# A change to a kernel

A Trainium2 kernel in raw Bass. Each change is traced through the code before it is run; then its result is given, and at the end why.

## The inputs

From the reference program:

~~~python
D_MODEL = 1024
BATCH = 1
SEQ = 1024
DEPTH = 1
CHUNK = 64
N_META = 16
Q_BLOCK = 128
NEG_INF = -1e30
RMS_EPS = 1e-6
ROPE_BASE = 10000.0
MLA_HEADS = 8
MLA_Q_LORA = 256
MLA_KV_LORA = 128
MLA_NOPE = 64
MLA_ROPE = 32
MLA_V = 64
DSA_HEADS = 8
DSA_HEAD_DIM = 64
IDX_HEADS = 8
IDX_DIM = 64
K_SEL_MAX = 256
REL_BUCKETS = 32
REL_MAX_DIST = 128
N_GROUPS = 4
EXPERTS_PER_GROUP = 8
N_EXPERTS = N_GROUPS * EXPERTS_PER_GROUP
TOP_K_EXPERTS = 2
D_EXPERT = 256
MOE_BLOCK = 128
IN_SPLITS = (
    MLA_Q_LORA,
    MLA_KV_LORA,
    MLA_ROPE,
    DSA_HEADS * DSA_HEAD_DIM,
    DSA_HEADS * DSA_HEAD_DIM,
    DSA_HEADS * DSA_HEAD_DIM,
    IDX_HEADS * IDX_DIM,
    IDX_DIM,
    IDX_HEADS,
    D_MODEL,
    D_MODEL,
)
IN_COLS = (MLA_Q_LORA + MLA_KV_LORA + MLA_ROPE + 3 * DSA_HEADS * DSA_HEAD_DIM
           + IDX_HEADS * IDX_DIM + IDX_DIM + IDX_HEADS + 2 * D_MODEL)
kernel_name = "hybrid_mla_dsa_hmoe_chunk_causal"
_drawn_inputs = setup_inputs
def setup_inputs(seed: int = 0) -> dict:
    key = jax.random.key(seed)
    ks = jax.random.split(key, 24)
    f32 = jnp.float32
    nrm = lambda k, shape, fan: jax.random.normal(k, shape, f32) * (fan ** -0.5)
    gain = lambda k, shape: 1.0 + 0.05 * jax.random.normal(k, shape, f32)
    H_A_OUT = MLA_HEADS * MLA_V
    H_B_OUT = DSA_HEADS * DSA_HEAD_DIM
    return {
        "x": jax.random.normal(ks[0], (BATCH, SEQ, D_MODEL), f32),
        "meta_tokens": jax.random.normal(ks[1], (N_META, D_MODEL), f32),
        "norm_mix_g": gain(ks[2], (DEPTH, D_MODEL)),
        "w_in": nrm(ks[3], (DEPTH, D_MODEL, IN_COLS), D_MODEL),
        "mla_cq_norm_g": gain(ks[4], (DEPTH, MLA_Q_LORA)),
        "mla_ckv_norm_g": gain(ks[5], (DEPTH, MLA_KV_LORA)),
        "w_mla_uq": nrm(ks[6], (DEPTH, MLA_Q_LORA, MLA_HEADS * (MLA_NOPE + MLA_ROPE)), MLA_Q_LORA),
        "w_mla_ukv": nrm(ks[7], (DEPTH, MLA_KV_LORA, MLA_HEADS * (MLA_NOPE + MLA_V)), MLA_KV_LORA),
        "w_branch_a": nrm(ks[8], (DEPTH, H_A_OUT, D_MODEL), H_A_OUT),
        "w_branch_b": nrm(ks[9], (DEPTH, H_B_OUT, D_MODEL), H_B_OUT),
        "w_out": nrm(ks[10], (DEPTH, D_MODEL, D_MODEL), D_MODEL),
        "rel_bias": 0.5 * jax.random.normal(ks[11], (REL_BUCKETS, DSA_HEADS), f32),
        "norm_ffn_g": gain(ks[12], (DEPTH, D_MODEL)),
        "w_router_group": nrm(ks[13], (DEPTH, D_MODEL, N_GROUPS), D_MODEL),
        "b_router_group": 0.01 * jax.random.normal(ks[14], (DEPTH, N_GROUPS), f32),
        "w_router_expert": nrm(ks[15], (DEPTH, D_MODEL, N_EXPERTS), D_MODEL),
        "b_router_expert": 0.01 * jax.random.normal(ks[16], (DEPTH, N_EXPERTS), f32),
        "w_exp_gate": nrm(ks[17], (DEPTH, N_EXPERTS, D_MODEL, D_EXPERT), D_MODEL),
        "w_exp_up": nrm(ks[18], (DEPTH, N_EXPERTS, D_MODEL, D_EXPERT), D_MODEL),
        "w_exp_down": nrm(ks[19], (DEPTH, N_EXPERTS, D_EXPERT, D_MODEL), D_EXPERT),
        "norm_final_g": gain(ks[20], (D_MODEL,)),
    }
def setup_inputs(seed=0):
    import zlib
    import numpy as np
    out = dict(_drawn_inputs(seed))
    spreads = {}
    factors = {'mla_cq_norm_g': 3.721,
     'mla_ckv_norm_g': 3.914,
     'b_router_group': 13.826,
     'b_router_expert': 13.754,
     'rel_bias': 3.605}
    for name, (base, spread) in spreads.items():
        noise = np.random.default_rng([zlib.crc32(name.encode()), seed]).standard_normal(out[name].shape)
        drawn = base * np.exp(spread * noise) if base else spread * noise
        out[name] = __import__('jax').numpy.asarray(drawn.astype(out[name].dtype))
    for name, factor in factors.items():
        out[name] = (out[name] * factor).astype(out[name].dtype)
    return out
~~~

## The kernel

This version passes the check below. Parts that the changes do not touch are left out, as marked.

~~~python
from contextlib import ExitStack
import numpy as np
import concourse.bass as bass
from concourse import mybir
ALU = mybir.AluOpType
ACT = mybir.ActivationFunctionType
AX = mybir.AxisListType
F32 = mybir.dt.float32
F32R = mybir.dt.float32r
BF16 = mybir.dt.bfloat16
I32 = mybir.dt.int32
P = 128
D = 1024
# ... lines 14 to 25 left out
NG, EPG, NE, FE = 4, 8, 32, 256
# ... lines 27 to 47 left out
    half = ROPE // 2
    inv = np.float32(10000.0) ** (-np.arange(half, dtype=np.float32) / np.float32(half))
    ang = np.arange(L, dtype=np.float32)[:, None] * inv[None, :].astype(np.float32)
    for at, table in ((K_COS, np.cos(ang)), (K_SIN, np.sin(ang))):
# ... lines 52 to 64 left out
def hybrid_layer(nc, a, out):
    ctx = ExitStack()
    with ctx:
        base = (nc.sbuf_base if isinstance(nc.sbuf_base, int) else nc.sbuf_base()) + 31 & ~31
        def at(name, shape, dt, off):
            return nc.alloc_sbuf_tensor_at(name, shape, dt, offset=base + off)
# ... lines 71 to 90 left out
        ps = ctx.enter_context(nc.psum_tensor("ps", [P, 8, 512], F32))
# ... lines 92 to 107 left out
        R_H, R_Q, R_K, R_V = 12288, 12288 + 33280, 12288 + 33280 + 32768, 12288 + 2 * 33280 + 32768
# ... lines 109 to 135 left out
        R_OT = small[0]
# ... lines 137 to 189 left out
        first = 1
# ... lines 191 to 273 left out
        with block() as blk:
            @blk.sync
            def _(sp):
# ... lines 277 to 287 left out
                sp.dma_start(gmixb[:, :], a["norm_mix_g"].to_broadcast([P, D])).then_inc(s_gb, 16)
# ... lines 289 to 488 left out
            def kv_copy(copy, u, n, done):
                kind, i, part = kv_jobs[n]
                bank = ps[:, 4 + n % 4, :]
                if kind == "k":
                    lo, hi = THIRD[part]
                    copy(KTa[0:NOPE, i + u, lo:hi], bank[NOPE * u:NOPE * (u + 1), 0:hi - lo]).then_inc(done, 1)
                elif n % 2 == u:
                    r = min(P, L - P * i)
                    copy(Va[0:r, i, :], bank[0:r, :]).then_inc(done, 1)
            @blk.scalar
            def _(act):
                def lead(p):
# ... lines 501 to 503 left out
                    act.copy(g_lead[p % 2][:, :, :], g_raw[p % 2][:, :, :]).then_inc(s_wh, 1)
                def rows_lead(b):
                    r = rows[b]
                    for half in range(2):
# ... lines 508 to 510 left out
                        act.copy(hHi[:, 4 * half:4 * half + 4, cols[b]:cols[b] + r], src).then_inc(s_hh, 1)
                def idx_out(n):
# ... lines 513 to 519 left out
                    else:
                        lo, hi = thirds[part]
                        act.copy(wiT[64:72, lo:hi], bank[64:72, 0:hi - lo]).then_inc(s_wp, 1)
                        for u in range(2):
                            act.copy(KiHi[64 * u:64 * (u + 1), lo:hi], bank[0:64, 0:hi - lo]).then_inc(s_ie, 1)
                def job_out(q, n):
# ... lines 526 to 534 left out
                    elif kind == "k":
                        act.copy(dst, src).then_inc(s_ge, 1)
                    else:
                        act.copy(stage[n % 4][0:hi - lo, 0:256], ps[0:hi - lo, item_bank(q), 0:256]).then_inc(s_ge, 1)
                    if n == first_job[p] + 1 and 3 <= p < NP - 1:
                        lead(p + 1)
                def latents_out(q, b):
# ... lines 542 to 546 left out
                    act.copy(lrn[b % 2][0:r, :], bank[:, 0:LR]).then_inc(s_lsq, 1)
# ... lines 548 to 552 left out
                    else:
                        act.copy(ss[0:r, 2 * b:2 * b + 1], con[0:r, 0:1]).then_inc(s_lsq, 1)
# ... lines 555 to 559 left out
                def latent_rows_out(q, b):
                    r, bank = rows[b], ps[:, item_bank(q), :]
                    act.wait_ge(s_gj, q + 1)
                    if b < NB:
                        for k in range(2):
                            act.activation(cqT[:, k, P * b:P * (b + 1)], bank[:, P * k:P * (k + 1)], ACT.Copy,
                                           scale=gcq[:, k:k + 1]).then_inc(s_lc, 1)
                    act.activation(ckvT[:, cols[b]:cols[b] + r], bank[:, 256:256 + r], ACT.Copy,
                                   scale=gckv[:, 0:1]).then_inc(s_lc, 1)
                    act.copy(krT[NOPE:QKD, cols[b]:cols[b] + r], bank[NOPE:QKD, 384:384 + r]).then_inc(s_ge, 1)
                for b in range(9):
# ... lines 571 to 575 left out
                    if b == 0:
                        act.wait_ge(s_relp, 3)
                        act.copy(relf[:, :], flat[0:H, 4 * 512:4 * 512 + REL]).then_inc(s_relc, 1)
# ... lines 579 to 588 left out
                act.copy(kw_lead[:, :, :], kw_raw[:, :, :]).then_inc(s_kwh, 1)
# ... lines 590 to 606 left out
                for q in range(EARLY, NI):
                    kind, n = items[q]
                    if kind == "job":
                        job_out(q, n)
                        if n == EARLY + 1:
                            act.wait_ge(s_lrw, 16)
                            act.copy(lr_lead[:, :, :], lr_raw[:, :, :]).then_inc(s_lrh, 1)
# ... lines 614 to 618 left out
                for k in range(2):
                    act.copy(KH[k][NOPE:QKD, :], krT[NOPE:QKD, :]).then_inc(s_h0, 1)
# ... lines 621 to 627 left out
                for n in range(len(kv_jobs)):
                    act.wait_ge(s_kv, n + 1)
                    kv_copy(act.copy, 0, n, s_kva)
                    if n == 2:
                        act.wait_ge(s_qea, NB)
                        act.copy(q_lead[0][0:QKD, :], QTa[0:QKD, 0, :]).then_inc(s_h0, 1)
                    if n == 4:
                        act.wait_ge(s_kva, 3)
                        act.copy(KH[0][0:NOPE, :], KTa[0:NOPE, 0, :]).then_inc(s_h0, 1)
            @blk.gpsimd
            def _(pool):
                def rest(p):
                    pool.wait_ge(s_wh, p + 1)
                    pool.tensor_tensor(g_rest[p % 2][:, :, :], g_raw[p % 2][:, :, :],
                                       g_lead[p % 2][:, :, :].bitcast(F32), ALU.subtract).then_inc(s_wl, 1)
# ... lines 643 to 690 left out
                pool.tensor_tensor(kw_rest[:, :, :], kw_raw[:, :, :], kw_lead[:, :, :].bitcast(F32),
                                   ALU.subtract).then_inc(s_kwl, 1)
                rest(4)
                pool.wait_ge(s_lrh, 1)
                pool.tensor_tensor(lr_rest[:, :, :], lr_raw[:, :, :], lr_lead[:, :, :].bitcast(F32),
                                   ALU.subtract).then_inc(s_lrl, 1)
# ... lines 697 to 707 left out
            def _(dve):
                def rows_rest(b):
                    r = rows[b]
                    for half in range(2):
# ... lines 712 to 715 left out
                        dve.tensor_tensor(hLo[:, own[0], own[1]], src, hHi[:, own[0], own[1]].bitcast(F32),
                                          ALU.subtract).then_inc(s_hl, 1)
                def rest(p):
                    dve.wait_ge(s_wh, p + 1)
                    dve.tensor_tensor(g_rest[p % 2][:, :, :], g_raw[p % 2][:, :, :],
                                      g_lead[p % 2][:, :, :].bitcast(F32), ALU.subtract).then_inc(s_wl, 1)
# ... lines 722 to 741 left out
                for n, (kind, p, t, part) in enumerate(idx_jobs):
                    bank = ps[:, 4 + n % 4, :]
                    dve.wait_ge(s_ie, 2 * (n + 1))
                    if kind == "q":
                        for u in range(2):
                            c, j = slice(512 * part, 512 * (part + 1)), 4 * p + 2 * t + u
                            lead = Qi2[64 * u:64 * (u + 1), j, c].bitcast(F32)
                            dve.tensor_tensor(Qi2[64 * (1 - u):64 * (2 - u), j, c],
                                              bank[64 * u:64 * (u + 1), :], lead, ALU.subtract).then_inc(s_il, 1)
                    else:
                        lo, hi = thirds[part]
                        for u in range(2):
                            dve.tensor_tensor(KiLo[64 * u:64 * (u + 1), lo:hi], bank[0:64, 0:hi - lo],
                                              KiHi[0:64, lo:hi].bitcast(F32), ALU.subtract).then_inc(s_il, 1)
# ... lines 756 to 837 left out
                for k in range(2):
                    dve.tensor_tensor(KL[k][NOPE:QKD, :], krT[NOPE:QKD, :], KH[k][NOPE:QKD, :].bitcast(F32),
                                      ALU.subtract).then_inc(s_h1, 1)
# ... lines 841 to 859 left out
                for n in range(len(kv_jobs)):
                    dve.wait_ge(s_kv, n + 1)
                    kv_copy(dve.tensor_copy, 1, n, s_kvd)
                    if n == 4:
                        dve.wait_ge(s_h0, 3)
                        dve.tensor_tensor(q_rest[0][0:QKD, :], QTa[0:QKD, 0, :], q_lead[0][0:QKD, :].bitcast(F32),
                                          ALU.subtract).then_inc(s_h1, 1)
                    if n == 7:
                        dve.wait_ge(s_h0, 4)
                        dve.tensor_tensor(KL[0][0:NOPE, :], KTa[0:NOPE, 0, :], KH[0][0:NOPE, :].bitcast(F32),
                                          ALU.subtract).then_inc(s_h1, 1)
# ... lines 871 to 892 left out
        s_qr, s_kr, s_vd, s_tb = ([sem(f"s_{nm}{k}") for k in range(2)] for nm in ("qr", "kr", "vd", "tb"))
# ... lines 894 to 912 left out
        for s in range(NSS + 2):
# ... lines 914 to 918 left out
            if s < NSS:
                ahead = {0: 4 * s + 5, 1: 4 * s + 6, 3: 4 * s + 7} if s % 2 == 0 else \
# ... lines 921 to 954 left out
        with block() as blk:
# ... lines 956 to 984 left out
            def _(pe):
# ... lines 986 to 1030 left out
                def turn(k):
                    kind, s, t = turns[k]
                    if kind == "p" and t == 0:
                        pe.wait_ge(s_ex, 4 * s + 4)
                        pe.wait_ge(s_z, 8 if s < 2 * H + 1 else 12)
                    if kind == "q":
                        pe.wait_ge(s_ot, s + 1)
                    if kind == "o":
                        pe.wait_ge(s_om, s + 1)
                    if before_on_bank[k] is not None:
                        emptied(before_on_bank[k])
                    if wide_before[k] is not None:
                        g = wide_before[k]
                        if sparse(g // 4):
                            pe.wait_ge(s_mx, g - 8 * H + 1)
                        else:
                            pe.wait_ge(s_ex, g + 1)
                    bank = bank_of(k)
                    for b in range(low(s, t) // P if kind == "p" else 0, 4):
                        dst = bank[:, P * b:P * (b + 1)]
                        if kind == "p":
                            mm = pe.transpose(dst, px(s, 4 * (s % 2) + b)[:, P * t:P * (t + 1)], ident)
                        elif kind == "q":
                            mm = pe.transpose(dst, oT[s % 2][:, P * b:P * (b + 1)], ident)
                        else:
                            mm = pe.transpose(dst, otok[s % 2][:, P * b:P * (b + 1)], ident)
                    mm.then_inc(s_t, 1)
# ... lines 1058 to 1080 left out
            def _(act):
# ... lines 1082 to 1094 left out
                for k in range(len(turns)):
                    kind, s, t = turns[k]
                    if kind == "p":
# ... lines 1098 to 1101 left out
                        act.copy(pH[n % RING][:, lo:512], bank_of(k)[:, lo:512]).then_inc(s_ld, 1)
                    for before in pv_after[k]:
# ... lines 1104 to 1109 left out
                        act.copy(oT[done % 2][:, :], ps[:, 7, :]).then_inc(s_ot, 1)
                    if kind == "o":
                        act.wait_ge(s_t, k + 1)
                        to, j = (ObT, s // 4 - 4) if sparse(s) else (OaT, s // 4)
                        act.copy(to[:, j, 512 * (s % 2):512 * (s % 2 + 1)], bank_of(k)).then_inc(s_oe, 1)
# ... lines 1115 to 1117 left out
            def _(dve):
# ... lines 1119 to 1150 left out
                for k in range(len(turns)):
# ... lines 1152 to 1154 left out
                    if kind == "p":
# ... lines 1156 to 1163 left out
                        dve.tensor_tensor(pL[n % RING][:, lo:512], bank_of(k)[:, lo:512],
                                          pH[n % RING][:, lo:512].bitcast(F32), ALU.subtract).then_inc(s_rs, 1)
# ... lines 1166 to 1174 left out
            def _(pool):
# ... lines 1176 to 1186 left out
                def values(hh):
# ... lines 1188 to 1198 left out
                    pool.tensor_tensor(to[:, 0:8, VD:2 * VD], raw[:, 0:8, :], to[:, 0:8, 0:VD].bitcast(F32),
                                       ALU.subtract).then_inc(s_vr, 1)
                    pool.tensor_tensor(to[0:META, 8, VD:2 * VD], raw[0:META, 8, :], to[0:META, 8, 0:VD].bitcast(F32),
                                       ALU.subtract).then_inc(s_vr, 1)
                def queries(hh):
                    k = hh % 2
                    if hh < H:
                        pool.tensor_copy(q_lead[k][0:QKD, :], QTa[0:QKD, hh, :]).then_inc(s_hl, 1)
                        pool.wait_ge(s_hl, 2 * hh - 1)
                        pool.tensor_tensor(q_rest[k][0:QKD, :], QTa[0:QKD, hh, :], q_lead[k][0:QKD, :].bitcast(F32),
                                           ALU.subtract).then_inc(s_hr, 1)
                    else:
# ... lines 1211 to 1213 left out
                        pool.tensor_tensor(QS[k][64:128, :], QR[k][64:128, :], QS[k][64:128, :].bitcast(F32),
                                           ALU.subtract).then_inc(s_hr, 1)
                        pool.wait_ge(s_hr, 2 * hh - 1)
                def keys(hh):
# ... lines 1218 to 1225 left out
                    pool.tensor_tensor(KL[k][0:rows_k, :], raw, KH[k][0:rows_k, :].bitcast(F32),
                                       ALU.subtract).then_inc(s_hr, 1)
# ... lines 1228 to 1255 left out
        def wo_leading(act, n):
            half, lo, hi = wo_part[n]
            act.copy(wo_lead[n][:, :, :], wo[half][:, :, lo:hi]).then_inc(s_ow, 1)
        def wo_remainder(dve, n):
            half, lo, hi = wo_part[n]
            dve.wait_ge(s_ow, n + 1)
            dve.tensor_tensor(wo_rest[half][:, :, lo:hi], wo[half][:, :, lo:hi],
                              wo_lead[n][:, :, :].bitcast(F32), ALU.subtract).then_inc(s_ol, 1)
# ... lines 1264 to 1291 left out
        with block() as blk:
            @blk.sync
            def _(sp):
# ... lines 1295 to 1319 left out
                sp.dma_start(gffn[:, :], a["norm_ffn_g"].to_broadcast([P, D])).then_inc(s_gf, 16)
# ... lines 1321 to 1394 left out
            def _(act):
                def weights_lead(m):
# ... lines 1397 to 1400 left out
                    act.copy(wb_lead[m % 2][:, :, :, :], wbr[m // 2 % 2][:, :, :, P * (m % 2):P * (m % 2 + 1)]
                             ).then_inc(s_bh, 1)
                def rows_lead(br, part, k):
                    c = slice(512 * part, 512 * (part + 1))
                    act.copy(o_lead[br][:, k:k + 2, c], (OaT, ObT)[br][:, k:k + 2, c]).then_inc(s_oh, 1)
                def turn(b):
                    act.wait_ge(s_t2, 2 * b + 1)
                    if b >= 2:
                        act.wait_ge(s_rp, b - 1)
                    act.copy(x2T[b % 2][:, 0:4, :], ps[:, 4, :].rearrange("p (k n) -> p k n", k=4)).then_inc(s_t2a, 1)
                def leading(b):
# ... lines 1412 to 1414 left out
                    act.copy(y_lead[b % 2][:, :, :], yT[:, :, P * b:P * (b + 1)]).then_inc(s_yh, 1)
# ... lines 1416 to 1431 left out
                for b in range(NB):
# ... lines 1433 to 1438 left out
                    turn(b)
            @blk.vector
            def _(dve):
                def weights_rest(m):
                    dve.wait_ge(s_bh, m + 1)
                    c = slice(P * (m % 2), P * (m % 2 + 1))
                    dve.tensor_tensor(wb_rest[m // 2 % 2][:, :, :, c], wbr[m // 2 % 2][:, :, :, c],
                                      wb_lead[m % 2][:, :, :, :].bitcast(F32), ALU.subtract).then_inc(s_bl, 1)
                def rows_rest(n):
# ... lines 1448 to 1450 left out
                    dve.tensor_tensor(o_rest[br][:, k:k + 2, c], (OaT, ObT)[br][:, k:k + 2, c],
                                      o_lead[br][:, k:k + 2, c].bitcast(F32), ALU.subtract).then_inc(s_ol2, 1)
# ... lines 1453 to 1462 left out
                def turn(b):
                    dve.wait_ge(s_t2, 2 * b + 2)
                    if b >= 2:
                        dve.wait_ge(s_rp, b - 1)
                    dve.tensor_copy(x2T[b % 2][:, 4:8, :],
                                    ps[:, 5, :].rearrange("p (k n) -> p k n", k=4)).then_inc(s_t2d, 1)
# ... lines 1469 to 1479 left out
                def remainder(b):
# ... lines 1481 to 1483 left out
                    dve.tensor_tensor(y_rest[b % 2][:, :, :], yT[:, :, P * b:P * (b + 1)],
                                      y_lead[b % 2][:, :, :].bitcast(F32), ALU.subtract).then_inc(s_yl, 1)
# ... lines 1486 to 1505 left out
                for b in range(NB):
# ... lines 1507 to 1517 left out
                    turn(b)
# ... lines 1519 to 1521 left out
            def _(pool):
# ... lines 1523 to 1528 left out
                for b in range(NB):
                    pool.wait_ge(s_s2, b + 1)
                    pool.tensor_scalar(var[:, b:b + 1], ss[:, b:b + 1], 1.0 / D, EPS, ALU.mult,
                                       ALU.add).then_inc(s_v2, 1)
                    pool.wait_ge(s_v2, b + 1)
                    pool.tensor_tensor(rstd[:, b:b + 1], var[:, b:b + 1], nhalf[:, b:b + 1],
                                       ALU.pow).then_inc(s_r2, 1)
# ... lines 1536 to 1542 stand in the diff
        wgu=[at(f"wgu{k}", [P, 2, KT, FE], F32, R_K + 24576 * k) for k in range(U)],
        wd=[at(f"wd{k}", [P, 2, D], F32, R_K + 24576 * k + 16384) for k in range(U)],
        iw=a["w_exp_gate"][0].rearrange("e (p k) f -> e p k f", k=KT),
        uw=a["w_exp_up"][0].rearrange("e (p k) f -> e p k f", k=KT),
        dw=a["w_exp_down"][0].rearrange("e (p k) d -> e p k d", k=2),
        WG=[sem(f"m_wg{u}") for u in range(U)],
        WD=[sem(f"m_wd{u}") for u in range(U)],
        end=R_K + 24576 * U)
def load_gate_up(sp, wts, n, u):
    for c, name in enumerate(("iw", "uw")):
        src = wts[name][n] if isinstance(n, int) else wts[name][bass.ds(n, 1)].rearrange("e p k f -> (e p) k f")
        sp.dma_start(wts["wgu"][u][:, c, :, :], src).then_inc(wts["WG"][u], 16)
def load_down(sp, wts, n, u):
    src = wts["dw"][n] if isinstance(n, int) else wts["dw"][bass.ds(n, 1)].rearrange("e p k d -> (e p) k d")
    sp.dma_start(wts["wd"][u][:, :, :], src).then_inc(wts["WD"][u], 16)
def moe_tables(nc, a, at, sem, block, ps, con, rl, upperb, onesb, R_H, R_K, wts, xn2_d, s_xos):
    EARLY, LATE, SMALL = 0, 1, 2
    home = [R_K + 2 * 24576, R_K + 3 * 24576, R_H + 9216]
# ... lines 1561 to 1581 left out
    both = t(EARLY, "r_both", NB, NE, dt=BF16)
# ... lines 1583 to 1606 left out
    keep = R_H
# ... lines 1608 to 1611 left out
    xs = [at(f"xs{k}", [P, D], F32, R_K + 24576 * U + 4096 * k) for k in range(U)]
    w_lead = [at(f"w_lead{k}", [P, 2, 2, FE], F32R, wts["end"] + 16384 + 4096 * k) for k in range(4)]
    s_rt, s_rx, s_rk, s_ab, s_sl, s_tt, s_xz = map(
        sem, ["s_rt", "s_rx", "s_rk", "s_ab", "s_sl", "s_tt", "s_xz"])
    wts["G"] = [sem(f"m_g{u}") for u in range(U)]
    wts["m_wl"] = sem("m_wl")
# ... lines 1618 to 1620 left out
    def loads(sp):
        for u in range(2):
            load_gate_up(sp, wts, u, u)
        for u in range(2):
            load_down(sp, wts, u, u)
        sp.wait_ge(wts["G"][1], 16)
        load_gate_up(sp, wts, 2, 2)
        load_down(sp, wts, 2, 2)
        sp.wait_ge(s_sl, 3)
        load_gate_up(sp, wts, 3, 3)
        load_down(sp, wts, 3, 3)
    def exponents(act):
# ... lines 1633 to 1635 left out
        act.wait_ge(wts["WG"][0], 32)
        for part in range(4):
            act.copy(w_lead[part][:, :, :, :], wts["wgu"][0][:, :, 2 * part:2 * part + 2, :]
                     ).then_inc(wts["m_wl"], 1)
    def gathers(pool):
# ... lines 1641 to 1646 left out
        for u in range(U):
            pool.indirect_dma_start(out=xs[u][:, :], out_offset=None, in_=xn2_d,
                                    in_offset=bass.IndirectOffsetOnAxis(ap=tok_i[:, u:u + 1], axis=0),
                                    bounds_check=T - 1, oob_is_err=False).then_inc(wts["G"][u], 16)
# ... lines 1651 to 1710 left out
    def choose(dve):
# ... lines 1712 to 1739 left out
        dve.tensor_tensor(e4[:, :, :], g, bc(gm[:, :].unsqueeze(2), NB, 4), ALU.subtract).then_inc(s_rx, 1)
        dve.tensor_tensor(dif[:, :], top[:, 1, :], top[:, 0, :], ALU.subtract).then_inc(s_rx, 1)
# ... lines 1742 to 1779 left out
    def weights(dve):
# ... lines 1781 to 1786 left out
        tt(dve, w_lo[:, :], w16, w_hi[:, :].bitcast(F32), ALU.subtract)
        linked(dve)
        for k, w in enumerate((w_hi, w_lo)):
# ... lines 1790 to 1794 left out
    def overflows(dve):
# ... lines 1796 to 1802 left out
        tt(dve, ovb[:, :], cumo[:, :], nov[:, :], ALU.subtract)
# ... lines 1804 to 1820 left out
        for k, w in enumerate((val[:, :], w_hi[:, :].bitcast(F32), w_lo[:, :].bitcast(F32))):
# ... lines 1822 to 1833 left out
        dve.wait_ge(s_sl, 3)
        tokens(dve, ps[:, 7, 0:NOV], slice(NE, NBLK))
        link(dve.tensor_copy(slot_w[:, NE:NBLK], ps[:, 7, NOV:2 * NOV]))
        linked(dve)
        tt(dve, slot_w[:, NE:NBLK], slot_w[:, NE:NBLK], ps[:, 7, 2 * NOV:3 * NOV], ALU.add)
        linked(dve)
    return dict(tok_i=tok_i, dst_i=dst_i, slot_w=slot_w, ov_e=ov_e, xs=xs, w_lead=w_lead, loads=loads,
# ... lines 1841 to 1847 stand in the diff
    ye = [at(f"ye{k}", [P, D], F32, R_H + 9216 + 4096 * k) for k in range(2)]
    xsT = [at(f"xsT{k}", [P, KT, P], F32, R_H + 17408 + 4096 * k) for k in range(2)]
    sg = at("sg", [P, FE], F32, R_H + 25600)
    hm = [at(f"hm{k}", [P, FE], F32, R_H + 26624 + 1024 * k) for k in range(2)]
    hmT = [at(f"hmT{k}", [P, 2, P], F32, R_H + 28672 + 1024 * k) for k in range(2)]
    tk = [at(f"tk{k}", [P, 1], I32, R_H + 704 + 32 * k) for k in range(U)]
    dk = [at(f"dk{k}", [P, 1], I32, R_H + 832 + 32 * k) for k in range(2)]
    wk = [at(f"wk{k}", [P, 1], F32, R_H + 896 + 32 * k) for k in range(2)]
# ... lines 1856 to 1864 stand in the diff
    with block() as blk:
        @blk.sync
        def _(sp):
            tabs["loads"](sp)
            sp.wait_ge(S["m_gp"], 4)
            load_gate_up(sp, wts, U, 0)
            with sp.Fori(1, NE // U - 1) as r:
                for u in range(U):
                    sp.wait_ge(S["m_gp"], r * (4 * U) + (4 * (u + 2) - 4 * U))
                    load_gate_up(sp, wts, r * U + (u + 1), (u + 1) % U)
                    sp.wait_ge(S["m_y"], r * U + (u + 1 - U))
                    load_down(sp, wts, r * U + u, u)
            for u in range(U):
                if u + 1 < U:
                    sp.wait_ge(S["m_gp"], 4 * (NE - 2 * U + u + 2))
                    load_gate_up(sp, wts, NE - U + u + 1, u + 1)
                sp.wait_ge(S["m_y"], NE - 2 * U + u + 1)
                load_down(sp, wts, NE - U + u, u)
        @blk.gpsimd
        def _(pool):
            tabs["gathers"](pool)
            def gather(n, r, u):
# ... lines 1887 to 1890 left out
                pool.sem_inc(S["m_ask"], 1)
# ... lines 1892 to 1894 left out
            def scatter(n, half, u, first):
                if not first:
                    pool.wait_ge(ST[u % 2], half * 16)
                pool.tensor_copy(dk[u % 2][:, :], dst_i[:, bass.ds(n, 1)]).then_inc(S["m_dk"], 1)
                pool.wait_ge(S["m_dk"], n + 1)
                pool.wait_ge(S["m_ya"], n + 1)
                pool.wait_ge(S["m_yd"], n + 1)
                pool.sem_inc(S["m_ask"], 1)
                pool.indirect_dma_start(out=ys_d, out_offset=bass.IndirectOffsetOnAxis(ap=dk[u % 2][:, 0:1], axis=0),
                                        in_=ye[u % 2][:, :], in_offset=None,
                                        bounds_check=2 * T - 1, oob_is_err=False).then_inc(ST[u % 2], 16)
# ... lines 1906 to 1914 left out
            for k in range(2):
                pool.wait_ge(ST[k], 16 * NE // 2)
# ... lines 1917 to 1925 left out
        def gate_up(pe, n, turn_n, u, first):
# ... lines 1927 to 1938 left out
        def hidden_T(pe, n, u, first):
            pe.wait_ge(S["m_h2"], n + 1)
            if not first:
                pe.wait_ge(S["m_ht"], n)
            for k in range(2):
                src = hm[u % 2][:, :].rearrange("p (c k) -> p k c", k=2)[:, k, :]
                mm = pe.transpose(ps[:, 4, P * k:P * (k + 1)], src, ident)
            mm.then_inc(S["m_th"], 1)
        def down(pe, n, turn_n, u, first):
            pe.wait_ge(WD[u], turn_n * 16 + 16)
            pe.wait_ge(S["m_ht"], n + 1)
# ... lines 1950 to 1959 stand in the diff
            def turn(n, r, u, first, up=True, ahead=True):
                if up:
                    gate_up(pe, n + 1, r + (u + 1) // U, (u + 1) % U, first)
                hidden_T(pe, n, u, first)
                if ahead:
                    xpose(pe, n + 2, r + (u + 2) // U, (u + 2) % U, False)
                down(pe, n, r, u, first)
# ... lines 1967 to 1971 left out
            for u in range(U):
                turn(u, 0, u, u == 0)
            with pe.Fori(1, NE // U - 1) as r:
                for u in range(U):
                    turn(r * U + u, r, u, False)
            for u in range(U):
                turn(NE - U + u, NE // U - 1, u, False, u < U - 1, u < U - 2)
        @blk.scalar
        def _(act):
            def lead(n, turn_n, u, part):
                if part == 0:
                    act.wait_ge(WG[u], turn_n * 32 + 32)
                act.wait_ge(S["m_gp"], n * 4 + (part - 3))
                act.copy(w_lead[part][:, :, :, :], wgu[u][:, :, 2 * part:2 * part + 2, :]).then_inc(S["m_wl"], 1)
            def front(n, u, first):
                for half in range(2):
                    act.wait_ge(S["m_tx"], n * 2 + (half + 1))
                    if not first:
                        act.wait_ge(S["m_gp"], n * 4 - 4)
                    act.copy(x_lead[u % 2][:, 4 * half:4 * half + 4, :],
                             ps[:, half, :].rearrange("p (k n) -> p k n", k=4)).then_inc(S["m_xa"], 1)
            def back(n, u, first):
                act.wait_ge(S["m_gp"], n * 4 + 4)
# ... lines 1995 to 2000 stand in the diff
                if not first:
# ... lines 2002 to 2016 stand in the diff
                lead(1, 0, 1, part)
# ... lines 2018 to 2029 stand in the diff
            def rest(n, u, part):
                dve.wait_ge(S["m_wl"], n * 4 + (part + 1))
                dve.tensor_tensor(w_rest[u][:, :, 2 * part:2 * part + 2, :], wgu[u][:, :, 2 * part:2 * part + 2, :],
                                  w_lead[part][:, :, :, :].bitcast(F32), ALU.subtract).then_inc(S["m_wr"], 1)
            def front(n, u):
                for half in range(2):
                    dve.wait_ge(S["m_xa"], n * 2 + (half + 1))
                    c = slice(4 * half, 4 * half + 4)
                    dve.tensor_tensor(x_rest[u % 2][:, c, :], ps[:, half, :].rearrange("p (k n) -> p k n", k=4),
                                      x_lead[u % 2][:, c, :].bitcast(F32), ALU.subtract).then_inc(S["m_xd"], 1)
            def hidden(n, u, first):
                dve.wait_ge(S["m_sg"], n + 1)
                if not first:
                    dve.wait_ge(S["m_th"], n - 1)
                dve.tensor_tensor(hm[u % 2][:, :], sg[:, :], ps[:, 2 + u % 2, 0:FE], ALU.mult).then_inc(S["m_h1"], 1)
                dve.wait_ge(S["m_h1"], n + 1)
                dve.tensor_tensor(hm[u % 2][:, :], hm[u % 2][:, :], ps[:, 2 + u % 2, FE:2 * FE],
                                  ALU.mult).then_inc(S["m_h2"], 1)
            def mid(n, u, first):
                dve.wait_ge(S["m_th"], n + 1)
                if not first:
# ... lines 2051 to 2068 stand in the diff
                mid(n, u, first)
                if ahead:
                    rest(n + 2, (u + 2) % U, 2)
                    front(n + 2, u)
# ... lines 2073 to 2079 stand in the diff
            rest(0, 0, 1)
            front(0, 0)
            rest(0, 0, 2)
            rest(0, 0, 3)
            tabs["slot_weights"](dve)
            tabs["overflows"](dve)
            for part in range(3):
                rest(1, 1, part)
            front(1, 1)
# ... lines 2089 to 2094 stand in the diff
                        rest(2, 2, part)
                    mid(0, 0, True)
                    rest(2, 2, 2)
# ... lines 2098 to 2112 stand in the diff
def overflow(nc, a, at, sem, block, ps, ident, xs, ye, xsT, sg, hm, hmT, tk, dk, wk, wts,
             tok_i, dst_i, slot_w, ov_e, xn2_d, ys_d):
    wgu, wd = wts["wgu"], wts["wd"]
    names = ["o_tk", "o_dk", "o_g", "o_tx", "o_x", "o_gu", "o_sg", "o_h1", "o_h2", "o_th", "o_ht",
             "o_y", "o_ye", "o_st", "o_wk", "o_done",
             "o_ask"]
    S = {n: sem(n) for n in names}
# ... lines 2120 to 2123 left out
    with block() as blk:
        @blk.sync
        def _(sp):
            with any_used(sp), sp.Fori(0, OVF) as b:
                with used(sp, b):
                    e = sp.value_load(ov_e[0:1, bass.ds(b, 1)], min_val=0, max_val=NE - 1)
                    sp.wait_ge(S["o_done"], b + 1)
                    load_gate_up(sp, wts, e, 0)
                    load_down(sp, wts, e, 0)
        @blk.gpsimd
        def _(pool):
            pool.sem_inc(S["o_done"], 1)
            with any_used(pool), pool.Fori(0, OVF) as b:
                with used(pool, b):
# ... lines 2138 to 2147 left out
                    pool.indirect_dma_start(out=ys_d,
                                            out_offset=bass.IndirectOffsetOnAxis(ap=dk[0][:, 0:1], axis=0),
                                            in_=ye[0][:, :], in_offset=None,
# ... lines 2151 to 2154 left out
        def _(pe):
            with any_used(pe), pe.Fori(0, OVF) as b:
                with used(pe, b):
# ... lines 2158 to 2162 left out
                    pe.wait_ge(wts["WG"][0], b * 32 + (NE // U + 1) * 32)
                    pe.wait_ge(wts["WD"][0], b * 16 + (NE // U + 1) * 16)
# ... lines 2165 to 2175 left out
                    for half in range(2):
                        for k in range(2):
                            mm = pe.matmul(ps[:, 5 + half, :], hmT[0][:, k, :],
                                           wd[0][:, k, 512 * half:512 * (half + 1)], start=(k == 0), stop=(k == 1))
# ... lines 2180 to 2187 left out
        def _(dve):
            with any_used(dve), dve.Fori(0, OVF) as b:
                with used(dve, b):
# ... lines 2191 to 2193 left out
                    dve.tensor_copy(wk[0][:, :], slot_w[:, bass.ds(b + NE, 1)]).then_inc(S["o_wk"], 1)
# ... lines 2195 to 2199 left out
                    dve.tensor_copy(hmT[0][:, :, :], ps[:, 4, 0:2 * P].rearrange("p (k n) -> p k n", k=2)
# ... lines 2201 to 2203 left out
                    dve.tensor_scalar(ye[0][:, :], ps[:, 5:7, :].rearrange("p h n -> p (h n)"), wk[0][:, 0:1],
                                      None, ALU.mult).then_inc(S["o_ye"], 1)
def final(nc, a, at, sem, block, h1, nhalf, ys_d, out, R_K, R_H, ss, var, rstd):
    ya = [at(f"fa{b}", [P, D], F32, R_K + 8192 * b) for b in range(NB)]
    yb = [at(f"fb{b}", [P, D], F32, R_K + 8192 * b + 4096) for b in range(NB)]
    gf = at("gfin", [P, D], F32, R_K + 65536)
    sq = at("fsq", [P, D], F32, R_K + 69632)
    fo = [at(f"fo{k}", [P, D], F32, R_K + 73728 + 4096 * k) for k in range(4)]
# ... lines 2212 to 2214 left out
    with block() as blk:
        @blk.sync
        def _(sp):
            for b in range(NB):
                for k, t in enumerate((ya, yb)):
                    sp.dma_start(t[b][:, :], ys_d[T * k + P * b:T * k + P * (b + 1), :]).then_inc(s_ls[b], 16)
                if b == 0:
                    sp.dma_start(gf[:, :], a["norm_final_g"].unsqueeze(0).to_broadcast([P, D])).then_inc(s_g, 16)
# ... lines 2223 to 2236 left out
        def _(pool):
            for b in range(NB):
                pool.wait_ge(s_sq, b + 1)
                pool.tensor_scalar(var[:, b:b + 1], ss[:, b:b + 1], 1.0 / D, EPS, ALU.mult, ALU.add).then_inc(s_v, 1)
# ... lines 2241 to 2276 left out
~~~

## The check

Each version is built for the chip and then run in the instruction-level simulator with its race detector on. The run must end, and the outputs must be finite and agree with the reference within bounds. A version can fail by a data race, a semaphore race, a deadlock, NaN or inf, wrong values, a read of memory that it has not written, or a refusal by the build. The simulator fills memory that was never written with NaN and refuses most reads of bytes that still belong to an earlier tile.

## Change 1, to the kernel above

~~~diff
--- before.py
+++ after.py
@@ -1536,7 +1536,7 @@
         wts = expert_weights(a, at, sem, R_K)
         tabs = moe_tables(nc, a, at, sem, block, ps, con, rl, upperb, onesb, R_H, R_K, wts, xn2_d, s_xos)
         experts(nc, a, at, sem, block, ps, flat, con, h1, nhalf, tabs, xn2_d, ys_d, out, R_H, R_K, ss, var, rstd,
-                wts)
+                wts, R_OT)
 U = 4
 def expert_weights(a, at, sem, R_K):
     return dict(
@@ -1841,7 +1841,7 @@
                 exponents=exponents, gathers=gathers, ranks=ranks, late_products=late_products, choose=choose,
                 weights=weights, overflows=overflows, slot_weights=slot_weights, late_tokens=late_tokens)
 def experts(nc, a, at, sem, block, ps, flat, con, h1, nhalf, tabs, xn2_d, ys_d, out, R_H, R_K, ss, var, rstd,
-            wts):
+            wts, R_OT):
     tok_i, dst_i, slot_w, ov_e = tabs["tok_i"], tabs["dst_i"], tabs["slot_w"], tabs["ov_e"]
     wgu, wd, WG, WD = wts["wgu"], wts["wd"], wts["WG"], wts["WD"]
     xs, w_lead = tabs["xs"], tabs["w_lead"]
@@ -1856,9 +1856,12 @@
     x_rest = [at(f"x_rest{k}", [P, KT, P], F32R, R_H + 1024 + 4096 * k) for k in range(2)]
     x_lead = [at(f"x_lead{k}", [P, KT, P], F32R, R_H + 17408 + 4096 * k) for k in range(2)]
     w_rest = [at(f"w_rest{u}", [P, 2, KT, FE], F32R, R_K + 24576 * u) for u in range(U)]
+    d_rest = [at(f"d_rest{u}", [P, 2, D], F32R, R_K + 24576 * u + 16384) for u in range(U)]
+    d_lead = at("d_lead", [P, 2, 512], F32R, R_OT)
+    h_lead, h_rest = (at(f"h_{nm}", [P, 2, P], F32R, R_H + 30720 + 1024 * k) for k, nm in enumerate(("lead", "rest")))
     ident = con[:, K_ID:K_ID + P]
     names = ["m_tk", "m_tx", "m_xa", "m_xd", "m_gp", "m_wr", "m_sg", "m_h1", "m_h2", "m_th", "m_ht",
-             "m_y", "m_ya", "m_yd", "m_st", "m_dk", "m_wk", "m_ask"]
+             "m_y", "m_ya", "m_yd", "m_st", "m_dk", "m_wk", "m_ask", "m_dl", "m_dr", "m_hl", "m_hr"]
     S = {n: sem(n) for n in names}
     S["m_wl"], G = wts["m_wl"], wts["G"]
     ST = [S["m_st"], sem("m_st1")]
@@ -1950,10 +1953,14 @@
             if not first:
                 pe.wait_ge(S["m_ya"], n)
                 pe.wait_ge(S["m_yd"], n)
-            for half in range(2):
-                for k in range(2):
-                    mm = pe.matmul(ps[:, 5 + half, :], hmT[u % 2][:, k, :], wd[u][:, k, 512 * half:512 * (half + 1)],
-                                   start=(k == 0), stop=(k == 1))
+            for k in range(2):
+                pe.matmul(ps[:, 6, :], hmT[u % 2][:, k, :], wd[u][:, k, 512:1024], start=(k == 0), stop=(k == 1))
+            pe.wait_ge(S["m_dr"], n + 1)
+            pe.wait_ge(S["m_hr"], n + 1)
+            for k in range(2):
+                pe.matmul(ps[:, 5, :], h_lead[:, k, :], d_lead[:, k, :], start=(k == 0), stop=False)
+                pe.matmul(ps[:, 5, :], h_lead[:, k, :], d_rest[u][:, k, 0:512], start=False, stop=False)
+                mm = pe.matmul(ps[:, 5, :], h_rest[:, k, :], d_lead[:, k, :], start=False, stop=(k == 1))
             mm.then_inc(S["m_y"], 1)
         @blk.tensor
         def _(pe):
@@ -1995,6 +2002,12 @@
                 if not first:
                     act.wait_ge(S["m_h2"], n)
                 act.activation(sg[:, :], ps[:, 2 + u % 2, 0:FE], ACT.Sigmoid).then_inc(S["m_sg"], 1)
+            def down_lead(n, turn_n, u):
+                act.wait_ge(WD[u], turn_n * 16 + 16)
+                act.copy(d_lead[:, :, :], wd[u][:, :, 0:512]).then_inc(S["m_dl"], 1)
+            def hidden_lead(n):
+                act.wait_ge(S["m_th"], n + 1)
+                act.copy(h_lead[:, :, :], ps[:, 4, 0:2 * P].rearrange("p (k n) -> p k n", k=2)).then_inc(S["m_hl"], 1)
             def result(n, half, u, first):
                 act.wait_ge(S["m_y"], n + 1)
                 act.wait_ge(S["m_wk"], n + 1)
@@ -2002,15 +2015,19 @@
                     act.wait_ge(ST[u % 2], half * 16)
                 act.activation(ye[u % 2][:, 0:512], ps[:, 5, :], ACT.Copy,
                                scale=wk[u % 2][:, 0:1]).then_inc(S["m_ya"], 1)
+                act.activation(ye[u % 2][:, 512:1024], ps[:, 6, :], ACT.Copy,
+                               scale=wk[u % 2][:, 0:1]).then_inc(S["m_yd"], 1)
             def turn(n, r, u, half, first, early, ahead=True):
                 if ahead:
                     for part in range(3):
                         lead(n + 2, r + (u + 2) // U, (u + 2) % U, part)
+                hidden_lead(n)
                 back(n + 1, u + 1, False)
                 if ahead:
                     front(n + 2, u, False)
                     lead(n + 2, r + (u + 2) // U, (u + 2) % U, 3)
                 result(n, half, u, first)
+                down_lead(n + 1, r + (u + 1) // U, (u + 1) % U)
             tabs["exponents"](act)
             front(0, 0, True)
             for part in range(3):
@@ -2018,12 +2035,14 @@
             front(1, 1, True)
             lead(1, 0, 1, 3)
             back(0, 0, True)
+            down_lead(0, 0, 0)
             for n in range(2):
                 turn(n, 0, n, 0, True, True)
             with act.Fori(0, (NE - 4) // 4) as r:
                 for u in range(4):
                     turn(r * 4 + (u + 2), r + (u + 2) // U, (u + 2) % U, r * 2 + (1 + u // 2), False, False)
-            turn(NE - 2, 0, 0, NE // 2 - 1, False, False, False)
+            turn(NE - 2, NE // U - 1, U - 2, NE // 2 - 1, False, False, False)
+            hidden_lead(NE - 1)
             result(NE - 1, NE // 2 - 1, 1, False)
         @blk.vector
         def _(dve):
@@ -2051,18 +2070,18 @@
                     dve.wait_ge(S["m_y"], n - 1)
                 dve.tensor_copy(hmT[u % 2][:, :, :], ps[:, 4, 0:2 * P].rearrange("p (k n) -> p k n", k=2)
                                 ).then_inc(S["m_ht"], 1)
+                dve.wait_ge(S["m_hl"], n + 1)
+                dve.tensor_tensor(h_rest[:, :, :], ps[:, 4, 0:2 * P].rearrange("p (k n) -> p k n", k=2),
+                                  h_lead[:, :, :].bitcast(F32), ALU.subtract).then_inc(S["m_hr"], 1)
                 if not first:
                     dve.wait_ge(S["m_ya"], n - 1)
                     dve.wait_ge(S["m_yd"], n - 1)
                 dve.tensor_copy(wk[u % 2][:, :], slot_w[:, bass.ds(n, 1)]).then_inc(S["m_wk"], 1)
-            def result(n, half, u, first):
-                dve.wait_ge(S["m_y"], n + 1)
-                dve.wait_ge(S["m_wk"], n + 1)
-                if not first:
-                    dve.wait_ge(ST[u % 2], half * 16)
-                dve.tensor_scalar(ye[u % 2][:, 512:1024], ps[:, 6, :], wk[u % 2][:, 0:1], None,
-                                  ALU.mult).then_inc(S["m_yd"], 1)
-            def turn(n, u, half, first, ahead=True):
+            def down_rest(n, u):
+                dve.wait_ge(S["m_dl"], n + 1)
+                dve.tensor_tensor(d_rest[u][:, :, 0:512], wd[u][:, :, 0:512], d_lead[:, :, :].bitcast(F32),
+                                  ALU.subtract).then_inc(S["m_dr"], 1)
+            def turn(n, u, first, ahead=True):
                 if ahead:
                     for part in range(2):
                         rest(n + 2, (u + 2) % U, part)
@@ -2073,7 +2092,7 @@
                 hidden(n + 1, u + 1, False)
                 if ahead:
                     rest(n + 2, (u + 2) % U, 3)
-                result(n, half, u, first)
+                down_rest(n + 1, (u + 1) % U)
             tabs["choose"](dve)
             tabs["weights"](dve)
             rest(0, 0, 0)
@@ -2089,6 +2108,7 @@
             rest(1, 1, 3)
             tabs["late_tokens"](dve)
             hidden(0, 0, True)
+            down_rest(0, 0)
             for n in range(2):
                 if n == 0:
                     for part in range(2):
@@ -2098,15 +2118,14 @@
                     front(2, 0)
                     hidden(1, 1, True)
                     rest(2, 2, 3)
-                    result(0, 0, 0, True)
+                    down_rest(1, 1)
                 else:
-                    turn(1, 1, 0, True)
+                    turn(1, 1, True)
             with dve.Fori(0, (NE - 4) // 4) as r:
                 for u in range(4):
-                    turn(r * 4 + (u + 2), (u + 2) % U, r * 2 + (1 + u // 2), False)
-            turn(NE - 2, 2, NE // 2 - 1, False, False)
+                    turn(r * 4 + (u + 2), (u + 2) % U, False)
+            turn(NE - 2, 2, False, False)
             mid(NE - 1, 1, False)
-            result(NE - 1, NE // 2 - 1, 1, False)
     overflow(nc, a, at, sem, block, ps, ident, xs, ye, xsT, sg, hm, hmT, tk, dk, wk, wts,
              tok_i, dst_i, slot_w, ov_e, xn2_d, ys_d)
     final(nc, a, at, sem, block, h1, nhalf, ys_d, out, R_K, R_H, ss, var, rstd)
~~~

### Trace

1. The diff, hunk by hunk.
- `experts` gains the argument `R_OT`.
- New tensors: `d_rest[u]` [P,2,D] F32R at `R_K + 24576*u + 16384`; `d_lead` [P,2,512] F32R at `R_OT`; `h_lead`, `h_rest` [P,2,P] F32R at `R_H + 30720` and `+31744`. New semaphores: `m_dl`, `m_dr`, `m_hl`, `m_hr`.
- PE `down`: bank 6 stays an fp32 product. Bank 5 becomes three F32R products per k, after waits on `m_dr` and `m_hr`.
- ACT: `down_lead` and `hidden_lead` are added. `result` also writes `ye[..., 512:1024]` from bank 6 and increments `m_yd`. The last turn's arguments become `NE // U - 1, U - 2`.
- DVE: `mid` adds the `h_rest` subtraction, `result` is removed, `down_rest` is added, and `turn` loses `half`.

2. Space and aliases. `d_rest[u]` has the bytes of `wd[u]`, 2*1024*4 = 8192 at the same offset, so the subtraction is in place, as `w_rest` is with `wgu`. `hmT[1]` ends at R_H + 28672 + 2048 = R_H + 30720, exactly where `h_lead` starts. `h_rest` ends at R_H + 32768, inside the 33280 bytes between `R_H` and `R_Q`. `d_lead` takes 4096 bytes at `small[0]`. The lines that size `small` and say who else uses it are left out. The printed table homes are in R_K and R_H, so no printed line puts another live tensor there.

3. Operands. `d_lead`, `h_lead`, `d_rest` and `h_rest` are all written as F32R by ACT or DVE and read as F32R by PE. The bank 6 product keeps F32 `hmT` and F32 `wd[u][:, k, 512:1024]`; `down_rest` writes only columns 0:512, so those weights survive. `h_rest` takes one PSUM input and one SBUF input; the Trainium skill (PSUM) permits one tensor input from PSUM. The bank 5 group runs k=0 lead with start, then accumulates, and stops on the last `h_rest` product. One group covers the whole bank, so no other group's bits are cleared.

4. First trip of the down weights. ACT `down_lead(0, 0, 0)` waits `WD[0]` >= 16, writes `d_lead`, `m_dl`=1. DVE `down_rest(0, 0)` waits `m_dl` >= 1, writes `d_rest[0]`, `m_dr`=1. PE `down(0)` waits `m_dr` >= 1 and `m_hr` >= 1. Every byte has a writer before its read.

5. Does `down_lead(n+1)` overwrite the single `d_lead` too early? It follows ACT `result(n)`, which waits `m_y >= n+1`. That increment sits on the final matmul of `down(n)`, and the Trainium skill (TensorE) says matmuls complete in program order. DVE's read for `down_rest(n)` precedes `m_dr`, which `down(n)` awaited. The buffer is free.

6. Indices on ACT. Turns 0 and 1 call `down_lead(1,0,1)` and `down_lead(2,0,2)`. In the loop at r=0: n=2 gives (3,0,3), n=3 gives (4,1,0), n=4 gives (5,1,1), n=5 gives (6,1,2). The last loop trip, r=6, ends at n=29 with slot 1 and turn 7, giving (30,7,2). The tail `turn(30, 7, 2, ...)` gives (31,7,3), waiting `WD[3]` >= 128, which is eight loads. Changing u from 0 to 2 keeps `u % 2` = 0, and `back(31, 3)` still uses bank 3. Then come `hidden_lead(31)` and `result(31)`. DVE: the tail turn does `down_rest(31, 3)`, then `mid(31, 1)`. Each new counter reaches 32.

7. Reload of `wd[u]`. SP waits `m_y` >= 1 before loading expert 4 into slot 0. `m_y`=1 follows `m_dr`=1, which follows `m_dl`=1, so ACT, DVE and PE are all finished with the slot. `overflow` reloads `wd[0]` whole, after `o_done`.

8. `h_lead` and `h_rest` are single-buffered. The writes for n wait on `m_th >= n+1`, incremented by `hidden_T(n)`, which PE issues after `down(n-1)`; in-order matmul completion covers PE's reads. DVE's read of the old `h_lead` precedes `m_hr` = n, which `down(n-1)` awaited.

9. Can `hidden_T(n+1)` overwrite bank 4 while the new readers still use it? Of these reads, its `m_ht` >= n+1 wait covers only the `hmT` copy. But `down(n)` comes earlier on PE and waits `m_hr >= n+1`, whose producer waited `m_hl`. Both new reads are finished.

10. Bank 4 between ACT and DVE. `hidden_lead(n)` and the `hmT` copy in `mid(n)` both wait only for `m_th >= n+1`, so two engines may read one bank and the same quadrants together. The Trainium skill (PSUM) says that reads against reads collide on the chip and return wrong data. For silicon this is a real hazard. It is not a data race in the usual sense, since neither access writes; `h_rest`, the other DVE read, is ordered by `m_hl`. The printed lines do not show whether the simulator reports two concurrent reads. This stays the largest open risk.

11. Removed DVE `result`: its waits were `m_y` n+1, `m_wk` n+1 and ST. ACT `result` has all three before both writes to `ye`. `scatter` still waits `m_ya` and `m_yd`, and PE `down(n+1)` waits both before writing banks 5 and 6. `wk[u % 2]` is rewritten after `m_ya` and `m_yd` >= n-1, which is two experts back. DVE's pacing is kept: `down_rest(n+1)` waits `m_dl` >= n+2, which follows `result(n)`.

12. Deadlock, middle turn n. ACT's leads need `m_gp` up to 4n+8, from `gate_up(n+1)`, which PE issues first and whose remainders DVE made in turn n-1. `hidden_lead(n)` needs `hidden_T(n)`, which needs `hidden(n)` from DVE turn n-1. DVE `mid(n)` needs `m_hl`, already reachable. `down(n)` needs `m_dr` from the end of DVE turn n-1, which needs `down_lead(n)`, after `result(n-1)` and hence `down(n-1)`. No edge points forward. In the last turn `ahead` is false and the chain is shorter.

13. Values: lead*lead + lead*rest + rest*lead drops only rest*rest, closer than one F32R product. Four semaphores are added; the total cannot be formed from the printed lines.

14. Weighing. No deadlock, overwritten buffer or wrong index was found. The riskiest new access is bank 4: overwriting it is closed by `pe.wait_ge(S["m_hr"], n + 1)`, while ACT and DVE reading it together is closed by no line. If the detector treats a read pair in one bank as a conflict, the failure is B; next comes an unseen tenant of `R_OT`. The forecast is a narrow pass.

Verdict before the run: it passes the check (chance of passing: 60 in 100).

### Result

The version failed with a data race.

~~~text
PsumBankConflict: PSUM bank conflict (core 0): Activation READ(ps) and the earlier DVE READ(ps) both use PSUM bank 4, partitions 0-31, and nothing orders them: the earlier instruction is DVE instruction #1372 and engine Activation is only synchronized with DVE instructions through #1368.
Prior Instruction I-14601 : DVE TensorCopy wait:S[m_th]>=1 out=[dt.float32@hmT0_12781_set:[[256, 128], [1, 256]]] in=[dt.float32@ps_set+2048:[[4096, 128], [1, 256]]]  update:S[m_ht]++1
Current Instruction I-14127 : ACT TensorCopy wait:S[m_th]>=1 out=[dt.float32r@h_lead_12804_set:[[256, 128], [1, 256]]] in=[dt.float32@ps_set+2048:[[4096, 128], [1, 256]]]  update:S[m_hl]++1
~~~

## Trying a fix

Step 10 names this fault: DVE #1372 is the `hmT[0]` copy, Activation's I-14127 the `h_lead` copy. Both read bank 4 after only `m_th` >= 1. A repair can order them; waiting `m_hl` before DVE's first bank read does so and covers `h_rest` too.

~~~diff
--- before.py
+++ after.py
@@ -2067,9 +2067,9 @@
             def mid(n, u, first):
                 dve.wait_ge(S["m_th"], n + 1)
+                dve.wait_ge(S["m_hl"], n + 1)
                 if not first:
                     dve.wait_ge(S["m_y"], n - 1)
                 dve.tensor_copy(hmT[u % 2][:, :, :], ps[:, 4, 0:2 * P].rearrange("p (k n) -> p k n", k=2)
                                 ).then_inc(S["m_ht"], 1)
-                dve.wait_ge(S["m_hl"], n + 1)
                 dve.tensor_tensor(h_rest[:, :, :], ps[:, 4, 0:2 * P].rearrange("p (k n) -> p k n", k=2),
                                   h_lead[:, :, :].bitcast(F32), ALU.subtract).then_inc(S["m_hr"], 1)
~~~

Each DVE read of bank 4 in `mid(n)` now follows ACT's completed `hidden_lead(n)`, and the next ACT read waits for a transpose issued after PE has awaited `m_hr`. The moved wait adds no cycle, because `hidden_lead(n)` needs nothing from `mid(n)`; no count or byte changes. The `sg` and `x_lead` readers already have such an order. An unseen tenant of `R_OT`, or a later fault the first stop hid, remains possible, but a pass is likely. Chance of passing: 84 in 100.

The patched version passed the check.

The run confirms that waiting for `m_hl` before the `hmT` copy ends the conflict and closes no cycle; the patched version was not run on a chip. The patch cures the fault and keeps the whole change. It gives up the overlap of the two copies: `m_ht`, which `down(n)` awaits before its bank 6 product, now also waits for ACT's read. The printed `sg` and `x_lead` handoffs are already ordered and need no mending.

## Why change 1 failed

The deciding rule is in the Trainium skill (PSUM): two engines may not access one bank and quadrant at once, two reads included. Before the change DVE alone read these columns in `mid`, so no order with ACT was needed. On a chip, overlapping ScalarE and VectorE reads were measured to raise `PSUM_COLLISION` and mostly return wrong data. This kernel on a chip: not run.

The trace in hindsight. Step 10 found the exact pair and then did not count it as a data race: "It is not a data race in the usual sense, since neither access writes". It left open whether the detector reports two reads. The check reports a PSUM bank conflict as a data race, and the skill page cited in that same step counts reads against reads. The step had already established the same wait and the same bank and quadrants; with no edge between the reads, the failure followed. Step 14 repeated that no line closes the pair and still forecast a pass, treating a documented hazard as a question of checker behaviour.

Step 10's reading of the `h_rest` access as ordered by `m_hl` holds. Step 14's second-ranked risk, another tenant of `R_OT`, did not appear: the patched version keeps `d_lead` there and passed. The closures in steps 5, 6, 8, 9 and 12 agree with the printed code, and the passing run met no fault in them.

To carry over. When a change adds an access by one engine to a PSUM bank and quadrant that another engine already accesses, look for an order between the two, by a semaphore from one to the other or by a chain of waits through other engines. Two waits on the same matmul increment leave the accesses unordered, and a read pair counts as a conflict too.
